# A change to a kernel

A Trainium2 kernel in Tile for eight cores. Each change is traced through the code before it is run; then its result is given, and at the end why.

## The inputs

From the reference program:

~~~python
D_MODEL = 1024
BATCH = 1
SEQ = 512
DEPTH = 1
N_META = 16
BLOCK_Q = 128
A_HEADS = 8
A_HEAD_DIM = 64
A_WIDTH = A_HEADS * A_HEAD_DIM
IDX_HEADS = 8
IDX_DIM = 64
TOPK_MAX = 256
B_HEADS = 8
B_NOPE = 64
B_ROPE = 32
B_V = 64
B_WIDTH = B_HEADS * B_V
Q_LORA = 256
KV_LORA = 128
ROPE_THETA = 10000.0
REL_BUCKETS = 32
REL_MAX_DIST = 128
D_MIX = A_WIDTH + B_WIDTH
IN_SPLITS = (
    A_WIDTH,
    A_WIDTH,
    A_WIDTH,
    A_WIDTH,
    IDX_HEADS * IDX_DIM,
    IDX_DIM,
    IDX_HEADS,
    Q_LORA,
    KV_LORA,
    B_ROPE,
    B_WIDTH,
)
D_IN = sum(IN_SPLITS)
IN_OFFSETS = tuple(int(v) for v in np.cumsum(IN_SPLITS)[:-1])
ALPHA = (2.0 * DEPTH) ** 0.25
BETA = (8.0 * DEPTH) ** -0.25
LN_EPS = 1e-5
RMS_EPS = 1e-6
NEG = float(np.finfo(np.float32).min)
kernel_name = "hymba_dsa_mla_deepnorm"
_drawn_inputs = setup_float32
def setup_float32(seed: int = 0) -> dict:
    key = jax.random.key(0)
    ks = jax.random.split(key, 16)
    f32 = jnp.float32
    nrm = lambda k, shape: jax.random.normal(k, shape, dtype=f32)
    return {
        "x": nrm(ks[0], (BATCH, SEQ, D_MODEL)),
        "meta_tokens": nrm(ks[1], (N_META, D_MODEL)),
        "ln_emb_g": 1.0 + 0.02 * nrm(ks[2], (D_MODEL,)),
        "ln_emb_b": 0.02 * nrm(ks[3], (D_MODEL,)),
        "w_in": nrm(ks[4], (DEPTH, D_MODEL, D_IN)) * D_MODEL ** -0.5,
        "w_uq": nrm(ks[5], (DEPTH, Q_LORA, B_HEADS * (B_NOPE + B_ROPE))) * Q_LORA ** -0.5,
        "q_norm_g": 1.0 + 0.02 * nrm(ks[6], (DEPTH, Q_LORA)),
        "w_ukv": nrm(ks[7], (DEPTH, KV_LORA, B_HEADS * (B_NOPE + B_V))) * KV_LORA ** -0.5,
        "kv_norm_g": 1.0 + 0.02 * nrm(ks[8], (DEPTH, KV_LORA)),
        "rel_bias": 0.2 * nrm(ks[9], (REL_BUCKETS, A_HEADS)),
        "w_out": nrm(ks[10], (DEPTH, D_MIX, D_MODEL)) * (D_MIX ** -0.5) * BETA,
        "ln_post_g": 1.0 + 0.02 * nrm(ks[11], (DEPTH, D_MODEL)),
        "ln_post_b": 0.02 * nrm(ks[12], (DEPTH, D_MODEL)),
    }
def setup_float32(seed=0):
    import zlib
    import numpy as np
    out = dict(_drawn_inputs(seed))
    spreads = {}
    factors = {'ln_emb_g': 2.732,
     'ln_emb_b': 2.824,
     'q_norm_g': 8.0,
     'kv_norm_g': 8.0,
     'rel_bias': 8.0,
     'ln_post_g': 2.829,
     'ln_post_b': 2.887}
    for name, (base, spread) in spreads.items():
        noise = np.random.default_rng([zlib.crc32(name.encode()), seed]).standard_normal(out[name].shape)
        drawn = base * np.exp(spread * noise) if base else spread * noise
        out[name] = __import__('jax').numpy.asarray(drawn.astype(out[name].dtype))
    for name, factor in factors.items():
        out[name] = (out[name] * factor).astype(out[name].dtype)
    return out
def setup_inputs():
    return {k: jnp.asarray(v).astype(jnp.bfloat16) for k, v in setup_float32(0).items()}
~~~

## The kernel

This version passes the check below. Parts that the changes do not touch are left out, as marked.

~~~python
import math
from contextlib import ExitStack
import numpy as np
import ml_dtypes
import concourse.bass as bass
from concourse import mybir
from concourse.replica_groups import get_cc_xor_peer_info
BF = mybir.dt.bfloat16
F16 = mybir.dt.float16
F32 = mybir.dt.float32
ACT = mybir.ActivationFunctionType
OP = mybir.AluOpType
AX = mybir.AxisListType
NEGBIG = -1.0e30
NC8 = 8
NO = 624
ALPHA = 2.0 ** 0.25
SCALE_B = 96.0 ** -0.5
GROUPS = [list(range(8))]
def input_shard_spec():
    return {}
def _bucket(d):
    d = np.maximum(d, 0)
    df = np.maximum(d, 1).astype(np.float32)
    large = 16 + (np.log(df / np.float32(16)) / np.float32(math.log(8.0)) * np.float32(16)).astype(np.int32)
    return np.where(d < 16, d, np.minimum(large, 31))
def _tables():
# ... lines 28 to 41 left out
    inv = (10000.0 ** (-np.arange(0, 32, 2, dtype=np.float32) / np.float32(32))).astype(np.float32)
    rp = np.zeros((8, 128, 144), np.float32)
    for cc in range(8):
# ... lines 45 to 56 left out
    ident = np.eye(128, dtype=np.float32)
    selg = np.concatenate([selg * (half[:, None] == 0), selg * (half[:, None] == 1)], axis=1)
    cid = np.concatenate([i2, ident], axis=1)
# ... lines 60 to 62 left out
    bf = ml_dtypes.bfloat16
    return oh.astype(bf), cm, rp, mb.astype(bf), sw, selg.astype(bf), cid.astype(bf)
def kernel(tc, ins, outs):
    nc = tc.nc
# ... lines 67 to 71 left out
    d_sel = nc.inline_tensor(sel_np, name="k_sel")
    d_id = nc.inline_tensor(id_np, name="k_id")
    d_sw = nc.inline_tensor(sw_np, name="k_sw")
    x, meta = ins["x"], ins["meta_tokens"]
    w_in, w_uq, w_ukv, w_out = ins["w_in"], ins["w_uq"], ins["w_ukv"], ins["w_out"]
    out = outs[0]
    pid = nc.partition_id()
    with ExitStack() as es, tc.sbuf_pool(name="sb", bufs=1) as sb, \
         tc.psum_pool(name="pj", bufs=6) as ppj, \
         tc.psum_pool(name="sc", bufs=1) as psc:
        def pj(name):
            return ppj.tile([128, 512], F32, name=name, tag="pj")
        def sc(name):
            return psc.tile([128, 1024], F32, name=name, tag="sc")
        def dep(a, b):
            tc.add_manual_dep(a.ins, b.ins.name, mybir.DependencyInfo(mybir.DependencyClass.Sync, mybir.DependencyReason.DATA), reason="order")
        def warm(n, w=512):
            wscr = pj("wscr")
            for _ in range(n):
                nc.tensor.matmul(wscr[:, 0:w], wz[:, 0:128], wz[:, 0:w], start=True, stop=True)
        mm, tr, act, dve, pool = nc.tensor.matmul, nc.tensor.transpose, nc.scalar, nc.vector, nc.gpsimd
        wI = sb.tile([128, 8, 584], BF, name="wI")
        wIv = w_in[0, :, 2048:2632].rearrange("(c p) n -> p c n", p=128)
        gB = sb.tile([80, 1024], BF, name="gB")
        hx = sb.tile([80, 1024], BF, name="hx")
        cid = sb.tile([128, 192], BF, name="cid")
        brow = sb.tile([1, 1024], BF, name="brow")
        prow = sb.tile([3, 128], BF, name="prow")
        nc.sync.dma_start(out=hx[0:64, :], in_=x[0].rearrange("(j c) d -> c j d", c=8)[bass.ds(pid, 1)].rearrange("c j d -> (c j) d"))
        nc.scalar.dma_start(out=gB[:], in_=ins["ln_emb_g"].rearrange("(a b) -> a b", a=1).to_broadcast([80, 1024]))
        nc.scalar.dma_start(out=cid[:], in_=d_id[:, :])
        nc.scalar.dma_start(out=hx[64:80, :], in_=meta[:, :])
        nc.scalar.dma_start(out=brow[:], in_=ins["ln_emb_b"].rearrange("(a b) -> a b", a=1))
        i2, ident = cid[:, 0:64], cid[:, 64:192]
        nc.scalar.dma_start(out=prow[0:2, :], in_=ins["q_norm_g"][0].rearrange("(a b) -> a b", b=128))
        nc.scalar.dma_start(out=prow[2:3, :], in_=ins["kv_norm_g"][0].rearrange("(a b) -> a b", b=128))
        rb = sb.tile([128, 8], BF, name="rb")
        nc.scalar.dma_start(out=rb[:], in_=ins["rel_bias"][:, :].unsqueeze(0).to_broadcast([4, 32, 8]))
        nc.sync.dma_start(out=wI[:, 0:2], in_=wIv[:, 0:2])
        nc.sync.dma_start(out=wI[:, 2:8], in_=wIv[:, 2:8])
        wfull = w_in[0].rearrange("(c p) n -> p c n", p=128)
        cm = sb.tile([128, 256], F32, name="cm")
        nc.sync.dma_start(out=cm[:], in_=d_cm[bass.ds(pid, 1)].rearrange("c p f -> (c p) f"))
        wC = sb.tile([128, 8, 416], BF, name="wC")
        nc.sync.dma_start(out=wC[:], in_=wfull[:, :, 2632:3048])
        def wslice(dst, base):
            return nc.sync.dma_start(out=dst, in_=wfull[:, :, base:base + 512].rearrange("p c (h n) -> p c h n", h=8)[:, :, bass.ds(pid, 1), :].rearrange("p c h n -> p c (h n)"))
        late1, lateb, late2, wod = [], [], [], []
        rp = sb.tile([128, 144], F32, name="rp")
        late1.append(nc.sync.dma_start(out=rp[:], in_=d_rp[bass.ds(pid, 1)].rearrange("c p f -> (c p) f")))
        rpq, rpk = rp[:, 0:64], rp[:, 64:144]
        wuq = sb.tile([128, 2, 768], BF, name="wuq")
        wKQ = sb.tile([128, 8, 128], BF, name="wKQ")
        wVa = sb.tile([128, 8, 64], BF, name="wVa")
        wG = sb.tile([128, 8, 128], BF, name="wG")
        wukv = sb.tile([128, 1024], BF, name="wukv")
        mb = sb.tile([128, 128], BF, name="mb")
        late1.append(nc.sync.dma_start(out=mb[:], in_=d_mb[bass.ds(pid, 1)].rearrange("c p f -> (c p) f")))
        oh = sb.tile([128, NO], BF, name="oh")
        late1.append(nc.sync.dma_start(out=oh[:], in_=d_oh[bass.ds(pid, 1)].rearrange("c p f -> (c p) f")))
        late1.append(wslice(wKQ[:, :, 0:64], 512))
        late1.append(wslice(wKQ[:, :, 64:128], 0))
        late1.append(nc.sync.dma_start(out=wukv[:], in_=w_ukv[0]))
        late1.append(nc.sync.dma_start(out=wuq[:], in_=w_uq[0].rearrange("(c p) n -> p c n", p=128)))
        late1.append(wslice(wVa[:], 1024))
        late2.append(wslice(wG[:, :, 0:64], 1536))
        late2.append(wslice(wG[:, :, 64:128], 3048))
        swp = sb.tile([128, 256], F32, name="swp")
        late2.append(nc.sync.dma_start(out=swp[:], in_=d_sw[:, :]))
        selg = sb.tile([128, 1024], BF, name="selg")
        late2.append(nc.sync.dma_start(out=selg[:], in_=d_sel[:, :]))
        wO = sb.tile([128, 8, 1024], BF, name="wO")
        for k in (4, 5, 6, 7, 0, 1, 2, 3):
            wod.append(nc.sync.dma_start(out=wO[:, k], in_=w_out[0, 128 * k:128 * k + 128]))
        lng = sb.tile([128, 2, 256], BF, name="lng")
        for k, nm_ in enumerate(("ln_post_g", "ln_post_b")):
            wod.append(nc.sync.dma_start(out=lng[:, k, :], in_=ins[nm_][0].rearrange("(a d) -> a d", a=4).unsqueeze(1).to_broadcast([4, 32, 256])))
        wz = sb.tile([128, 512], BF, name="wz")
        nc.vector.memset(wz[:], 0.0)
        ones = sb.tile([1, 80], BF, name="ones")
        nc.vector.memset(ones[:], 1.0)
        epsv = sb.tile([128, 4], F32, name="epsv")
        nc.vector.memset(epsv[:, 2:3], -1.0)
        eps = sb.tile([128, 2], F32, name="eps")
        nc.vector.memset(eps[:, 0:1], 1e-5)
        nc.vector.memset(eps[:, 1:2], 1e-5 / ALPHA ** 2)
        nc.vector.memset(epsv[:, 0:1], -0.5)
        nc.vector.memset(epsv[0:64, 1:2], 1.0)
        nc.vector.memset(epsv[64:128, 1:2], 0.125)
        kig = sb.tile([128, 8, 64], F16, name="kig")
        hTg = sb.tile([128, 8, 8, 64], F16, name="hTg")
        kag = sb.tile([64, 8, 528], F16, name="kag")
        qag = sb.tile([64, 8, 64], F16, name="qag")
        gg = sb.tile([128, 8, 64], F16, name="gg")
        vng = sb.tile([128, 8, 4, 64], F16, name="vng")
        vmg = sb.tile([128, 8, 64], F16, name="vmg")
        kbg = sb.tile([128, 8, 2, 64], F16, name="kbg")
        czg = sb.tile([128, 4, 128], F16, name="czg")
        yg = [sb.tile([128, 8, 256], BF, name="yg0"), sb.tile([128, 8, 256], BF, name="yg1")]
        nc.vector.memset(vmg[:], 0.0)
        cc = es.enter_context(tc.collective(replica_groups=GROUPS, sems=8, shared_outs=[
            kig[:], hTg[:], kag[:], qag[:], gg[:], vng[:], vmg[64:80], kbg[:], czg[:], yg[0][:], yg[1][:]]))
        s_ki, s_h, s_ka, s_va, s_kb, s_g, *s_y = cc.sems
        def send(sem, dst, src, inc=0, **kw):
            return inc + cc.remote_dma_broadcast_einops(dst, src, remote_sem=sem, **kw)
        ET = mybir.EngineType
        order = es.enter_context(ExitStack())
        order.enter_context(tc.manual_schedule(engines={ET.PE, ET.DVE, ET.Activation, ET.Pool}))
        rbx = sb.tile([128, 528], BF, name="rbx")
        pool.memset(rbx[:], 0.0)
        PMA = sb.tile([128, 8, 64], F16, name="PMA")
        PMB = sb.tile([128, 8, 64], F16, name="PMB")
        qaz = sb.tile([64, 4, 8, 2, 16], F16, name="qaz")
        pool.memset(qaz[:], 0.0)
        pool.memset(PMB[:], 0.0)
        id16 = sb.tile([128, 128], F16, name="id16")
        st = sb.tile([80, 2, 6], F32, name="st")
        mv = sb.tile([80, 2], F32, name="mv")
        rstd = sb.tile([80, 2], F32, name="rstd")
        xg = sb.tile([80, 1024], F16, name="xg")
        for i in range(2):
            dve.bn_stats(st[:, i, :], hx[:, 512 * i:512 * i + 512])
        pool.tensor_tensor(xg[:, 0:512], hx[:, 0:512], gB[:, 0:512], OP.mult)
        dve.bn_aggr(mv[:], st[:])
        act.activation(rstd[:, 0:1], mv[:, 1:2], ACT.Abs_reciprocal_sqrt, bias=eps[0:80, 0:1])
        act.activation(rstd[:, 1:2], mv[:, 1:2], ACT.Exp, scale=0.0)
        dve.tensor_tensor(xg[:, 512:1024], hx[:, 512:1024], gB[:, 512:1024], OP.mult)
        for a in range(4):
            ps_ = slice(32 * a, 32 * a + 32)
            pool.tensor_copy(rbx[ps_].rearrange("b (g w) -> b g w", w=132)[:, :, 0:128].rearrange("b g (h q) -> b g h q", q=16)[:, :, :, a],
                             rb[ps_].unsqueeze(1).to_broadcast([32, 4, 8]))
        dve.tensor_copy(id16[:], ident)
        d1 = sb.tile([80, 80], F16, name="d1")
        d2 = sb.tile([80, 80], F16, name="d2")
        dve.tensor_scalar(d1[:], id16[0:80, 0:80], rstd[:, 0:1], None, OP.mult)
        dve.tensor_scalar(d2[:], d1[:], mv[:, 0:1], -1.0, OP.mult, OP.mult)
        hT = sb.tile([128, 8, 64], F16, name="hT")
        hmx = sb.tile([128, 8, 80], F16, name="hmx")
        pzs = [pj("pz0"), pj("pz1")]
        pzv = [p_[:, 0:320].rearrange("p (c n) -> p c n", c=4) for p_ in pzs]
        warm(16)
        for c in range(8):
            mm(pzv[c // 4][:, c % 4, :], brow[0:1, 128 * c:128 * c + 128], ones[:], start=(c % 4 == 0), stop=False, skip_group_check=True)
        for i in range(2):
            for k in range(4):
                c = 4 * i + k
                cs = slice(128 * c, 128 * c + 128)
                mm(pzv[i][:, k, :], xg[:, cs], d1[:], start=False, stop=False, skip_group_check=True)
            for k in range(4):
                c = 4 * i + k
                cs = slice(128 * c, 128 * c + 128)
                mm(pzv[i][:, k, :], gB[:, cs], d2[:], start=False, stop=True, skip_group_check=True)
            cs = slice(4 * i, 4 * i + 4)
            if i == 0:
                act.copy(hT[:, cs], pzv[i][:, :, 0:64])
                act.copy(hmx[:, cs, 64:80], pzv[i][:, :, 64:80])
            else:
                dve.tensor_copy(hT[:, cs], pzv[i][:, :, 0:64])
                dve.tensor_copy(hmx[:, cs, 64:80], pzv[i][:, :, 64:80])
        pk = pj("pk")
        for c in range(8):
            for s0 in (0, 64):
                mm(pk[s0:s0 + 64, 0:64], wI[:, c, 512:576], hT[:, c, :], start=(c == 0), stop=(c == 7))
        ki = sb.tile([128, 64], F16, name="ki")
        kev = dve.tensor_scalar(ki[:], pk[:, 0:64], 0.125, None, OP.mult)
        inc = send(s_ki, kig[:], ki[:], repeat="R p f -> S p R f")
        cc.wait_inc(s_ki, inc, acquire=[kig[:]])
        inc = send(s_h, hTg[:], hT[:], repeat="R p c f -> S p R c f")
        cc.wait_inc(s_h, inc, acquire=[hTg[:]])
        for d in late1:
            dep(d, kev)
        pw = pj("pw")
        wiv = wI[:, :, 576:584].rearrange("p c (a b) -> p c b a", b=2)
        for h2 in range(2):
            for c in range(8):
                mm(pw[64 * h2:64 * h2 + 64, 0:4], hT[:, c, :], wiv[:, c, h2, :], start=(c == 0), stop=(c == 7))
        wv = sb.tile([128, 4], F32, name="wv")
        act.mul(wv[:], pw[:, 0:4], 8.0 ** -0.5)
        wsel = sb.tile([128, 4, 64], F16, name="wsel")
# ... lines 251 to 256 left out
        qi = sb.tile([128, 4, 64], F16, name="qi")
        act.copy(qi[:].rearrange("p a b -> p (a b)"), pq[:, 0:256])
        pool.tensor_copy(hmx[:, :, 0:64], hT[:])
        wkr = sb.tile([128, 8, 32], BF, name="wkr")
# ... lines 261 to 265 left out
        parT = sb.tile([128, 4], F32, name="parT")
        act.copy(parT[:, 0:3], pTb[:, 0:3])
        act.mul(parT[:, 3:4], parT[:, 2:3], SCALE_B)
        gkv = parT[:, 2:3]
        rr = sb.tile([128, 4, 512], F16, name="rr")
# ... lines 271 to 282 left out
        def latent(c0, c1):
            for c in range(c0, c1):
                mm(pc[0:80, 0:384], hmx[:, c, :], wC[:, c, 0:384], start=(c == 0), stop=(c == 7))
# ... lines 286 to 296 left out
        s = sb.tile([128, 256], F32, name="s")
        dve.tensor_tensor(s[:], psS[:, 0:256], cm, OP.add)
        lst = sb.tile([128, 112], F32, name="lst")
        s2 = sb.tile([128, 256], F32, name="s2")
        def rounds():
            for i in range(14):
                cur = s if i == 0 else s2
                yield dve.max(lst[:, 8 * i:8 * i + 8], cur[:])
                if i < 13:
                    yield dve.match_replace(s2[:], lst[:, 8 * i:8 * i + 8], cur[:], -3.0e38)
        chain = rounds()
        def top(n):
            for _ in range(n):
                next(chain, None)
        sq = sb.tile([80, 256], F16, name="sq")
        ss = sb.tile([80, 8], F32, name="ss")
        act.activation(sq[:, 0:128], pc[0:80, 256:384], ACT.Square, scale=128.0 ** -0.5, accum_out=ss[:, 1:2])
        act.activation(sq[:], pc[0:80, 0:256], ACT.Square, scale=1.0 / 16, accum_out=ss[:, 0:1])
        for k in (1, 0):
            pool.tensor_scalar(ss[:, 2 + k:3 + k], ss[:, k:k + 1], 1e-6, None, OP.add)
            pool.tensor_tensor(ss[:, 4 + k:5 + k], ss[:, 2 + k:3 + k], epsv[0:80, 0:1], OP.pow)
        kps = sb.tile([128, 80], F32, name="kps")
        act.copy(kps[:], pkp[:, 0:80])
        cz = sb.tile([80, 256], F16, name="cz")
        vn = sb.tile([80, 128], F16, name="vn")
        kbo = sb.tile([128, 2, 64], F16, name="kbo")
        kbm = sb.tile([128, 2, 16], F16, name="kbm")
        act.mul(vn[:], pc[0:80, 256:384], ss[:, 5:6])
        pool.tensor_tensor(kbo[:, 1, :], kps[:, 0:64], rpk[:, 0:64], OP.mult)
        pool.tensor_tensor(kbm[:, 1, :], kps[:, 64:80], rpk[:, 64:80], OP.mult)
        bt = sb.tile([128, 576], BF, name="bt")
        pbx = sc("pb")
        pb, pbm = pbx[:, 0:512], pbx[:, 512:1024]
        for G in range(4):
            mm(pb, rbx[:, 128 * G:128 * G + 128], oh[:, 112 - 32 * G:624 - 32 * G].rearrange("b (k i r) -> b k r i", k=4, i=16), start=(G == 0), stop=False)
        mm(pbx[:, 384:512], ident, mb[:], start=False, stop=True)
        for G in range(4):
            mm(pbm[:, 0:64].rearrange("p (k s) -> p k s", s=16), rbx[:, 128 * G:128 * G + 128],
# ... lines 335 to 338 left out
        def head_qk(c0, c1):
            for c in range(c0, c1):
                mm(pkq[:], wKQ[:, c, :], hTg[:, :, c, :], start=(c == 0), stop=(c == 7))
        head_qk(0, 2)
        tr(pctv[:, 2, :], vn[:], id16[0:80, 0:80])
        kbev = act.copy(kbo[:, 0, :], pctv[:, 2, 0:64])
        act.copy(kbm[:, 0, :], pctv[:, 2, 64:80])
        inc = send(s_kb, kbg[:], kbo[:], repeat="R p a f -> S p R a f")
        wuqh = wuq[:].rearrange("p c (h d) -> p c h d", h=8)
        wuqx = wuq[:].rearrange("p c (h d) -> p (c h) d", h=8)
        wqr = sb.tile([128, 2, 8, 32], BF, name="wqr")
        wqrx = wqr[:].rearrange("p c h d -> p (c h) d")
        pool.tensor_copy(wqrx[:, :, 0:16], wuqx[:, :, 80:96])
        pool.tensor_copy(wqrx[:, :, 16:32], wuqx[:, :, 64:80])
        for kt in range(4):
            inc = send(s_kb, czg[:, kt, :], vn[16 * kt:16 * kt + 16, :], inc, repeat="R p f -> S (R p) f")
        cc.wait_inc(s_kb, inc, acquire=[kbg[:], czg[:]])
        act.mul(cz[:], pc[0:80, 0:256], ss[:, 4:5])
        act.copy(bt[:, 64:576], pb)
        act.copy(bt[:, 0:64], pbm[:, 0:64])
# ... lines 359 to 361 left out
        wukT = sb.tile([128, 4, 128], BF, name="wukT")
        head_qk(2, 5)
        for p in range(4):
            for h2 in range(2):
                tr(pwtb[64 * h2:64 * h2 + 64, p, :], wukvh[:, 2 * p + h2, 0:64], ident)
        tr(pctv[:, 0, :], cz[:, 0:128], id16[0:80, 0:80])
        tr(pctv[:, 1, :], cz[:, 128:256], id16[0:80, 0:80])
        cqT = sb.tile([128, 2, 64], F16, name="cqT")
        act.copy(wukT[:], pwtb)
        top(9)
        for i in range(2):
            dve.tensor_scalar(cqT[:, i, :], pctv[:, i, 0:64], parT[:, i:i + 1], None, OP.mult)
        head_qk(5, 8)
        pkm = pj("pkm")
        for c in range(8):
            mm(pkm[0:64, 0:16], wKQ[:, c, 0:64], hmx[:, c, 64:80], start=(c == 0), stop=(c == 7))
        kq = sb.tile([128, 528], F16, name="kq")
        vaT = sb.tile([128, 528], F16, name="vaT")
        act.mul(kq[:, 0:512], pkq[:], epsv[:, 1:2])
        kaev = act.copy(kq[0:64, 512:528], pkm[0:64, 0:16])
        for d in late2:
            dep(d, kaev)
        inc = send(s_ka, kag[:], kq[0:64, :], repeat="R p f -> S p R f")
        inc = send(s_ka, qag[:], kq[64:128, 0:512], inc, rearrange="R p (S f) -> S p R f")
        cc.wait_inc(s_ka, inc, acquire=[kag[:], qag[:]])
        pqn = pj("pqn")
        for p in range(4):
# ... lines 389 to 391 left out
        qn = sb.tile([128, 4, 64], F16, name="qn")
# ... lines 393 to 399 left out
        def head_v(k0, k1):
            for k in range(k0, k1):
                for e in range(2):
                    mm(pva[64 * e:64 * e + 64, 0:512], wVa[:, 2 * k + e, :], hTg[:, :, 2 * k + e, :], start=(k == 0), stop=(k == 3))
# ... lines 404 to 412 left out
        qps = sb.tile([128, 4, 8, 16], F16, name="qps")
# ... lines 414 to 419 left out
        ql = sb.tile([128, 4, 8, 16], F16, name="ql")
        for h2 in range(2):
# ... lines 422 to 424 left out
        def keys(v, kts):
            return v[:, :, 0:16 * kts].rearrange("d r (k i) -> d k r i", i=16)
        def soft(name, g, src, nm):
            n = 16 + 128 * (g + 1)
            P = sb.tile([128, 528], F16, name="P" + name, tag="P", bufs=4)
            l = sb.tile([128, 2], F32, name="l" + name, tag="l", bufs=4)
            act.activation(P[:, 0:n], src, ACT.Exp, bias=nm[:, 0:1], accum_out=l[:, 0:1])
            dg = sb.tile([128, 128], F16, name="dg" + name, tag="dg", bufs=4)
            return P, dg, l
        def inv(Pd):
            P, dg, l = Pd
            dve.reciprocal(l[:, 1:2], l[:, 0:1])
            dve.tensor_scalar(dg[:], id16[:], l[:, 1:2], None, OP.mult)
        def flip(g, P, dg, pt, pmeta):
            for kt in range(g + 1):
                mm(pt[:, 128 * kt:128 * kt + 128], P[:, 16 + 128 * kt:144 + 128 * kt], dg[:], start=True, stop=True)
            mm(pmeta, P[:, 0:16], dg[:], start=True, stop=True)
        def out_T(eng, PT, g, pt):
            o = PT[:, 0:g + 1, :, 16 * g:16 * g + 16]
            i = pt[:, 0:128 * (g + 1)].rearrange("p (k h j) -> p k h j", k=g + 1, h=8)
            if eng == 1:
                dve.tensor_copy(o, i)
            else:
                act.copy(o, i)
        PTB = sb.tile([128, 4, 8, 64], F16, name="PTB")
        def room(name, g):
            n = 128 * (g + 1)
            if g == 3:
                t = sc(name)
                return t[:, 496:512], t[:, 512:1024], t[:, 496:1024]
            t = pj(name)
            return t[:, 0:16], t[:, 16:16 + n], t[:, 0:16 + n]
        def b_scores(g):
            tm, tk, ta = room("sB", g)
            n = 128 * (g + 1)
            lq = ql[:, g].rearrange("p h j -> p (h j)")
            lp = qps[:, g].rearrange("p h j -> p (h j)")
            mm(tm, lq, kbm[:, 0, :], start=True, stop=False, skip_group_check=True)
            mm(tm, lp, kbm[:, 1, :], start=False, stop=True, skip_group_check=True)
            mm(tk, lq, keys(kbg[:, :, 0], g + 1), start=(g == 3), stop=False, skip_group_check=True)
            mm(tk, lp, keys(kbg[:, :, 1], g + 1), start=False, stop=False, skip_group_check=True)
            mm(tk[:, n - 128:n], ident, mb, start=False, stop=True, skip_group_check=True)
            return ta
        def b_max(g):
            nm = sb.tile([128, 1], F32, name="nmB", tag="nm", bufs=4)
            dve.tensor_reduce(nm[:], qs[g], AX.X, OP.max, negate=True)
            return soft("B", g, qs[g], nm)
        def b_flip(g, Pd):
            pt = pj("ptB")
            flip(g, Pd[0], Pd[1], pt, pm[64:80, 128 * g:128 * g + 128])
            out_T(0, PTB, g, pt)
        vas = sb.tile([128, 4, 64], F16, name="vas")
        vam = sb.tile([16, 64], F16, name="vam")
        def va_send():
            pvt = pj("pvt")
            pvv = pvt[:, 0:320].rearrange("p (k d) -> p k d", d=64)
            for kt in range(4):
                mm(pvv[:, kt, :], vaT[:, 128 * kt:128 * kt + 128], i2, start=True, stop=True)
            mm(pvv[0:16, 4, :], vaT[:, 512:528], i2, start=True, stop=True)
            act.copy(vas[:], pvv[:, 0:4, :])
            vaev = act.copy(vam[:], pvv[0:16, 4, :])
            for d in wod[:4]:
                dep(d, vaev)
        def pinv(Pd):
            P, dg, l = Pd
            pool.tensor_tensor(l[:, 1:2], l[:, 0:1], epsv[:, 2:3], OP.pow)
            pool.tensor_scalar(dg[:], id16[:], l[:, 1:2], None, OP.mult)
        slot = {}
        def a_scores(g):
            if g == 0:
                t = pj("sA01")
                slot[0] = t[:, 0:16], t[:, 16:144], t[:, 0:144]
                slot[1] = t[:, 144:160], t[:, 160:416], t[:, 144:416]
            elif g > 1:
                slot[g] = room("sA", g)
            tm, tk, ta = slot[g]
            for p in range(4):
                for h2 in range(2):
                    h = 2 * p + h2
                    lq = qaz[:, g, h].rearrange("d a j -> d (a j)")
                    mm(tm[32 * p:32 * p + 32], lq, kag[:, h, 512:528], start=(h2 == 0 and g != 1), stop=False, skip_group_check=True)
            for h2 in range(2):
                for p in range(4):
                    h = 2 * p + h2
                    lq = qaz[:, g, h].rearrange("d a j -> d (a j)")
                    mm(tk[32 * p:32 * p + 32], lq, keys(kag[:, h, 0:512].rearrange("d (r i) -> d r i", r=8), g + 1), start=(h2 == 0 and g == 3), stop=False, skip_group_check=True)
        def a_bias(g):
            tm, tk, ta = slot[g]
            mm(tm, ident, bt[:, 16 * (3 - g):16 * (3 - g) + 16], start=False, stop=True, skip_group_check=True)
            mm(tk, ident, bt[:, 64 + 128 * (3 - g):576], start=False, stop=False, skip_group_check=True)
        qaz2 = qaz[:].rearrange("d g (p b) a j -> d b a p g j", b=2)
        def rcp(Pd):
            dve.reciprocal(Pd[2][:, 1:2], Pd[2][:, 0:1])
        def adiag(Pd):
            act.mul(Pd[1][:], id16[:], Pd[2][:, 1:2])
        qs = [b_scores(0), b_scores(1), b_scores(2)]
        p0 = b_max(0)
# ... lines 522 to 526 left out
        top(1)
        qs.append(b_scores(3))
        p3 = b_max(3)
        for p_ in (p0, p1, p2):
# ... lines 531 to 535 left out
        for h2 in range(2):
            pool.tensor_copy(qaz2[:, h2, h2], qag[:].rearrange("d (p b) (g j) -> d b p g j", b=2, g=4)[:, h2])
        inc = send(s_va, vng[:], vas[:], repeat="R p k f -> S p R k f")
        inc = send(s_va, vmg[64:80], vam[:], inc, repeat="R p f -> S p R f")
        cc.wait_inc(s_va, inc, acquire=[vng[:], vmg[64:80]])
        pool.memset(PMA[:], 0.0)
        top(27)
        a_scores(0)
        a_bias(0)
        a_scores(1)
        a_bias(1)
        a_scores(2)
        a_bias(2)
        pm = pj("pmB")
        b_flip(0, p0)
        adiag(p3)
        pgt = pj("pgt")
        for c in range(8):
            mm(pgt[:], wG[:, c, :], hTg[:, :, c, :], start=(c == 0), stop=(c == 7))
        th = sb.tile([128, 512], F32, name="th")
        act.activation(th[:], pgt[:], ACT.Tanh, scale=0.5)
        gs = sb.tile([128, 512], F16, name="gs")
        b_flip(1, p1)
        pO = pj("pO")
        mm(pO[:, 0:112], swp[:, 0:128], lst[:], start=True, stop=True)
        a_scores(3)
        b_flip(2, p2)
        a_bias(3)
        b_flip(3, p3)
        act.copy(PMB[64:80].rearrange("p h (g j) -> p g h j", g=4), pm[64:80, :].rearrange("p (g h j) -> p g h j", g=4, h=8))
        ob = sb.tile([128, 4, 64], F32, name="ob")
        mix = sb.tile([128, 8, 64], F16, name="mix")
        mrg = sb.tile([128, 112], F32, name="mrg")
        dve.tensor_tensor(mrg[:], lst[:, ::-1], pO[:, 0:112], OP.max)
        thr = sb.tile([128, 1], F32, name="thr")
        dve.tensor_reduce(thr[:], mrg[:], AX.X, OP.min)
        mneg = sb.tile([128, 256], BF, name="mneg")
        dve.tensor_scalar(mneg[:], s[:], thr[:, 0:1], NEGBIG, OP.is_lt, OP.mult)
        gev = dve.scalar_tensor_tensor(gs[:], th[:], 1.0, pgt[:], OP.add, OP.mult)
        for d in wod[4:]:
            dep(d, gev)
        inc = send(s_g, gg[:], gs[:], rearrange="R p (S f) -> S p R f")
        cc.wait_inc(s_g, inc, acquire=[gg[:]])
        for g in (3, 2, 1, 0):
            tk = slot[g][1]
            n = 128 * (g + 1)
            for hf in range(2):
                m = min(256, n - 256 * hf)
                if m > 0:
                    mm(tk[:, 256 * hf:256 * hf + m], selg[:, 512 * hf + 128 * g:512 * hf + 128 * g + 128],
                       mneg[:, 0:m], start=False, stop=True, skip_group_check=True)
        PTA = sb.tile([128, 4, 8, 64], F16, name="PTA")
        Pd = {}
        nms = {}
        def a_max(g):
            nms[g] = sb.tile([128, 1], F32, name="nmA", tag="nm", bufs=4)
            dve.tensor_reduce(nms[g][:], slot[g][2], AX.X, OP.max, negate=True)
        def a_exp(g):
            Pd[g] = soft("A", g, slot[g][2], nms[g])
        pctx = pj("pctx")
        pcv = pctx[:].rearrange("p (h j) -> p h j", h=8)
        mm(pctx[:], vn[:], PMB[0:80].rearrange("p h j -> p (h j)"), start=True, stop=False)
        for kt in range(4):
            mm(pcv[:, :, 16 * kt:64], czg[:, kt, :], PTB[:, kt, :, 16 * kt:64], start=False, stop=(kt == 3))
        a_max(3)
        a_exp(3)
        a_max(2)
        a_exp(2)
        a_max(1)
        a_max(0)
        a_exp(1)
        a_exp(0)
        ctx = sb.tile([128, 8, 64], F16, name="ctx")
        act.mul(ctx[:].rearrange("p a b -> p (a b)"), pctx[:], gkv)
        for g in (3, 2, 1, 0):
            inv(Pd[g])
        warm(4)
        ggv = gg[:].rearrange("p (a b) j -> p b a j", a=4)
        gtm = [sb.tile([128, 4, 64], F16, name="gta"), sb.tile([128, 4, 64], F16, name="gtb")]
        for ab in (0, 1):
            for h2 in range(2):
                pool.tensor_copy(gtm[ab][64 * h2:64 * h2 + 64], ggv[64 * ab:64 * ab + 64, h2])
        pmh = [pj("pmA0"), pj("pmA1")]
        pts = {}
        def a_flip(g):
            pts[g] = pj("ptA")
            flip(g, Pd[g][0], Pd[g][1], pts[g], pmh[g < 2][64:80, 128 * (g % 2):128 * (g % 2) + 128])
        def pma_copy(H):
            act.copy(PMA[64:80, :, 32 - 32 * H:64 - 32 * H].rearrange("p h (g j) -> p g h j", g=2),
                     pmh[H][64:80, 0:256].rearrange("p (g h j) -> p g h j", g=2, h=8))
        def resid(H, pout):
            b0 = 32 - 32 * H
            for i in range(4):
                for c in range(2):
                    mm(pout[32 * i:32 * i + 32, 128 * c:128 * c + 128], hT[:, 2 * i + c, b0:b0 + 32], id16[:], start=(c == 0), stop=False, skip_group_check=True)
        def pv(H):
            poa = pj("poa")
            b0 = 32 - 32 * H
            for kt in range(4 - 2 * H):
                lo = max(b0, 16 * kt)
                for p in range(4):
                    for h2 in range(2):
                        h = 2 * p + h2
                        mm(poa[64 * h2:64 * h2 + 64, 32 * p + lo - b0:32 * p + 32], vng[:, h, kt, :], PTA[:, kt, h, lo:b0 + 32],
                           start=(kt == 0 and p == 0), stop=False, skip_group_check=True)
            for p in range(4):
                for h2 in range(2):
                    h = 2 * p + h2
                    mm(poa[64 * h2:64 * h2 + 64, 32 * p:32 * p + 32], vmg[:, h, :], PMA[:, h, b0:b0 + 32], start=False, stop=True, skip_group_check=True)
            dve.scalar_tensor_tensor(mix[:, 0:4, b0:b0 + 32], poa[:, 0:128].rearrange("p (a j) -> p a j", a=4), 0.5 / ALPHA, gtm[0][:, :, b0:b0 + 32], OP.mult, OP.mult)
        def proj(H, pout, ks):
            b0 = 32 - 32 * H
            for k in ks:
                for i in range(4):
                    mm(pout[32 * i:32 * i + 32, 0:256], mix[:, k, b0:b0 + 32], wO[:, k, 256 * i:256 * i + 256], start=False, stop=(k == 3), skip_group_check=True)
        def norm(H, pout):
            so = sb.tile([128, 6], F32, name=f"so{H}")
            mo = sb.tile([128, 4], F32, name=f"mo{H}")
            me = sb.tile([128, 4], F32, name=f"me{H}")
            y1 = sb.tile([128, 256], F32, name=f"y1{H}")
            yo = sb.tile([128, 256], BF, name=f"yo{H}")
            pst = pj("pst")
            dve.bn_stats(so[:], pout[:, 0:256])
            dve.bn_aggr(mo[:, 0:2], so[:])
            dve.scalar_tensor_tensor(mo[:, 1:2], mo[:, 0:1], mo[:, 0:1], mo[:, 1:2], OP.mult, OP.add)
            mm(pst[:, 0:2], swp[:, 128:256], mo[:, 0:2], start=True, stop=True)
            dve.tensor_scalar(me[:, 2:3], pst[:, 0:1], pst[:, 0:1], pst[:, 1:2], OP.mult, OP.subtract)
            act.activation(me[:, 3:4], me[:, 2:3], ACT.Abs_reciprocal_sqrt, scale=-1.0, bias=eps[:, 1:2])
            dve.scalar_tensor_tensor(y1[:], pout[:, 0:256], pst[:, 0:1], lng[:, 0, :], OP.subtract, OP.mult)
            dve.scalar_tensor_tensor(yo[:], y1[:], me[:, 3:4], lng[:, 1, :], OP.mult, OP.add)
            return yo
        ov = out[0].rearrange("(j c) (a d) -> a j c d", c=8, a=4)
        def deliver(H, yo):
            b0 = 32 - 32 * H
            for arm in tc.SwitchCoreId(engines=[ET.Pool, ET.SP, ET.Activation][:2 + H], n=128):
                r = arm.logical % 8
                to = get_cc_xor_peer_info(arm.logical, r)
                cc.remote_dma(yg[H][:, r, :], yo[:], remote_sem=s_y[H], pid=to.peer_pid, routing_id=to.peer_routing_id, dma_engine_mask=to.peer_dma_mask)
                if r == 0:
                    total = sum(bin(get_cc_xor_peer_info(arm.logical + q, q).peer_dma_mask).count("1") for q in range(8))
                    cc.wait_inc(s_y[H], total, acquire=[yg[H][:]])
                for a_ in range(4):
                    eng = (nc.sync, nc.scalar)[H * a_ % 2]
                    ps_ = slice(32 * a_, 32 * a_ + 32)
                    if r == 0:
                        eng.dma_start(out=ov[a_, b0:b0 + 32], in_=yg[H][ps_])
                    else:
                        eng.dma_start(out=ov[a_, b0:b0 + 32, r], in_=yo[ps_])
        po = [sc("pout0"), pj("pout1")]
        a_flip(3)
        warm(1)
        a_flip(2)
        resid(0, po[0])
        a_flip(1)
        a_flip(0)
        out_T(1, PTA, 3, pts[3])
        out_T(0, PTA, 2, pts[2])
        pob = pj("pob")
        for p in range(4):
            for h2 in range(2):
                mm(pob[64 * h2:64 * h2 + 64, 64 * p:64 * p + 64], wukvh[:, 2 * p + h2, 64:128], ctx[:, 2 * p + h2, :], start=True, stop=True)
        pma_copy(0)
        act.mul(ob[:].rearrange("p a b -> p (a b)"), pob[:, 0:256], 0.5 / ALPHA)
        pool.tensor_tensor(mix[:, 4:8, :], ob[:], gtm[1][:], OP.mult)
        out_T(1, PTA, 1, pts[1])
        out_T(0, PTA, 0, pts[0])
        pma_copy(1)
        act.activation(epsv[:, 3:4], eps[:, 1:2], ACT.Abs_reciprocal_sqrt)
        resid(1, po[1])
        pv(0)
        proj(0, po[0], (4, 5, 6, 7))
        pv(1)
        proj(0, po[0], (0, 1, 2, 3))
        proj(1, po[1], (4, 5, 6, 7))
        yo0 = norm(0, po[0])
        proj(1, po[1], (0, 1, 2, 3))
        order.close()
        deliver(0, yo0)
        with tc.manual_schedule(engines={ET.PE, ET.DVE, ET.Activation, ET.Pool}):
            yo1 = norm(1, po[1])
        deliver(1, yo1)
~~~

## The check

Each version is built for the chip and then run in the instruction-level simulator with its race detector on. The run must end, and the outputs must be finite and agree with the reference within bounds. A version can fail by a data race, a semaphore race, a deadlock, NaN or inf, wrong values, a read of memory that it has not written, or a refusal by the build. The simulator fills memory that was never written with NaN and refuses most reads of bytes that still belong to an earlier tile. Tile gives a tile its slot at its first write; tiles of one tag take their slots in the order in which the code first writes them, while other ready work may be reordered; a deadlock over slots is found when the kernel is built.

## Change 1, to the kernel above

~~~diff
--- before.py
+++ after.py
@@ -97,17 +97,17 @@
         cid = sb.tile([128, 192], BF, name="cid")
         brow = sb.tile([1, 1024], BF, name="brow")
         prow = sb.tile([3, 128], BF, name="prow")
+        nc.sync.dma_start(out=wI[:, 0:2], in_=wIv[:, 0:2])
         nc.sync.dma_start(out=hx[0:64, :], in_=x[0].rearrange("(j c) d -> c j d", c=8)[bass.ds(pid, 1)].rearrange("c j d -> (c j) d"))
         nc.scalar.dma_start(out=gB[:], in_=ins["ln_emb_g"].rearrange("(a b) -> a b", a=1).to_broadcast([80, 1024]))
-        nc.scalar.dma_start(out=cid[:], in_=d_id[:, :])
         nc.scalar.dma_start(out=hx[64:80, :], in_=meta[:, :])
         nc.scalar.dma_start(out=brow[:], in_=ins["ln_emb_b"].rearrange("(a b) -> a b", a=1))
+        nc.scalar.dma_start(out=cid[:], in_=d_id[:, :])
         i2, ident = cid[:, 0:64], cid[:, 64:192]
         nc.scalar.dma_start(out=prow[0:2, :], in_=ins["q_norm_g"][0].rearrange("(a b) -> a b", b=128))
         nc.scalar.dma_start(out=prow[2:3, :], in_=ins["kv_norm_g"][0].rearrange("(a b) -> a b", b=128))
         rb = sb.tile([128, 8], BF, name="rb")
         nc.scalar.dma_start(out=rb[:], in_=ins["rel_bias"][:, :].unsqueeze(0).to_broadcast([4, 32, 8]))
-        nc.sync.dma_start(out=wI[:, 0:2], in_=wIv[:, 0:2])
         nc.sync.dma_start(out=wI[:, 2:8], in_=wIv[:, 2:8])
         wfull = w_in[0].rearrange("(c p) n -> p c n", p=128)
         cm = sb.tile([128, 256], F32, name="cm")
@@ -140,9 +140,11 @@
         late2.append(nc.sync.dma_start(out=swp[:], in_=d_sw[:, :]))
         selg = sb.tile([128, 1024], BF, name="selg")
         late2.append(nc.sync.dma_start(out=selg[:], in_=d_sel[:, :]))
-        wO = sb.tile([128, 8, 1024], BF, name="wO")
+        wown = sb.tile([128, 1024], BF, name="wown")
+        late2.append(nc.sync.dma_start(out=wown[:], in_=w_out[0].rearrange("(k p) n -> k p n", p=128)[bass.ds(pid, 1)].rearrange("k p n -> (k p) n")))
+        wO = sb.tile([128, 8, 4, 258], BF, name="wO")
         for k in (4, 5, 6, 7, 0, 1, 2, 3):
-            wod.append(nc.sync.dma_start(out=wO[:, k], in_=w_out[0, 128 * k:128 * k + 128]))
+            wod.append(nc.sync.dma_start(out=wO[:, k, :, 0:256], in_=w_out[0, 128 * k:128 * k + 128].rearrange("p (a d) -> p a d", a=4)))
         lng = sb.tile([128, 2, 256], BF, name="lng")
         for k, nm_ in enumerate(("ln_post_g", "ln_post_b")):
             wod.append(nc.sync.dma_start(out=lng[:, k, :], in_=ins[nm_][0].rearrange("(a d) -> a d", a=4).unsqueeze(1).to_broadcast([4, 32, 256])))
@@ -169,8 +171,9 @@
         czg = sb.tile([128, 4, 128], F16, name="czg")
         yg = [sb.tile([128, 8, 256], BF, name="yg0"), sb.tile([128, 8, 256], BF, name="yg1")]
         nc.vector.memset(vmg[:], 0.0)
+        wsm = sb.tile([128, 8, 1], F32, name="wsm")
         cc = es.enter_context(tc.collective(replica_groups=GROUPS, sems=8, shared_outs=[
-            kig[:], hTg[:], kag[:], qag[:], gg[:], vng[:], vmg[64:80], kbg[:], czg[:], yg[0][:], yg[1][:]]))
+            kig[:], hTg[:], kag[:], qag[:], gg[:], vng[:], vmg[64:80], kbg[:], czg[:], wsm[:], yg[0][:], yg[1][:]]))
         s_ki, s_h, s_ka, s_va, s_kb, s_g, *s_y = cc.sems
         def send(sem, dst, src, inc=0, **kw):
             return inc + cc.remote_dma_broadcast_einops(dst, src, remote_sem=sem, **kw)
@@ -185,6 +188,7 @@
         pool.memset(qaz[:], 0.0)
         pool.memset(PMB[:], 0.0)
         id16 = sb.tile([128, 128], F16, name="id16")
+        dve.tensor_copy(id16[:], ident)
         st = sb.tile([80, 2, 6], F32, name="st")
         mv = sb.tile([80, 2], F32, name="mv")
         rstd = sb.tile([80, 2], F32, name="rstd")
@@ -200,7 +204,6 @@
             ps_ = slice(32 * a, 32 * a + 32)
             pool.tensor_copy(rbx[ps_].rearrange("b (g w) -> b g w", w=132)[:, :, 0:128].rearrange("b g (h q) -> b g h q", q=16)[:, :, :, a],
                              rb[ps_].unsqueeze(1).to_broadcast([32, 4, 8]))
-        dve.tensor_copy(id16[:], ident)
         d1 = sb.tile([80, 80], F16, name="d1")
         d2 = sb.tile([80, 80], F16, name="d2")
         dve.tensor_scalar(d1[:], id16[0:80, 0:80], rstd[:, 0:1], None, OP.mult)
@@ -549,16 +552,24 @@
         pm = pj("pmB")
         b_flip(0, p0)
         adiag(p3)
+        wsu = sb.tile([128, 1], F32, name="wsu")
+        act.activation(wown[:], wown[:], ACT.Copy, scale=1.0 / 1024, accum_out=wsu[:])
         pgt = pj("pgt")
         for c in range(8):
             mm(pgt[:], wG[:, c, :], hTg[:, :, c, :], start=(c == 0), stop=(c == 7))
         th = sb.tile([128, 512], F32, name="th")
         act.activation(th[:], pgt[:], ACT.Tanh, scale=0.5)
         gs = sb.tile([128, 512], F16, name="gs")
+        gev = dve.scalar_tensor_tensor(gs[:], th[:], 1.0, pgt[:], OP.add, OP.mult)
+        for d in wod[4:]:
+            dep(d, gev)
+        inc = send(s_g, gg[:], gs[:], rearrange="R p (S f) -> S p R f")
+        inc = send(s_g, wsm[:], wsu[:], inc, repeat="R p f -> S p R f")
+        cc.wait_inc(s_g, inc, acquire=[gg[:], wsm[:]])
         b_flip(1, p1)
+        a_scores(3)
         pO = pj("pO")
         mm(pO[:, 0:112], swp[:, 0:128], lst[:], start=True, stop=True)
-        a_scores(3)
         b_flip(2, p2)
         a_bias(3)
         b_flip(3, p3)
@@ -571,11 +582,6 @@
         dve.tensor_reduce(thr[:], mrg[:], AX.X, OP.min)
         mneg = sb.tile([128, 256], BF, name="mneg")
         dve.tensor_scalar(mneg[:], s[:], thr[:, 0:1], NEGBIG, OP.is_lt, OP.mult)
-        gev = dve.scalar_tensor_tensor(gs[:], th[:], 1.0, pgt[:], OP.add, OP.mult)
-        for d in wod[4:]:
-            dep(d, gev)
-        inc = send(s_g, gg[:], gs[:], rearrange="R p (S f) -> S p R f")
-        cc.wait_inc(s_g, inc, acquire=[gg[:]])
         for g in (3, 2, 1, 0):
             tk = slot[g][1]
             n = 128 * (g + 1)
@@ -594,40 +600,35 @@
             Pd[g] = soft("A", g, slot[g][2], nms[g])
         pctx = pj("pctx")
         pcv = pctx[:].rearrange("p (h j) -> p h j", h=8)
-        mm(pctx[:], vn[:], PMB[0:80].rearrange("p h j -> p (h j)"), start=True, stop=False)
         for kt in range(4):
-            mm(pcv[:, :, 16 * kt:64], czg[:, kt, :], PTB[:, kt, :, 16 * kt:64], start=False, stop=(kt == 3))
-        a_max(3)
-        a_exp(3)
-        a_max(2)
-        a_exp(2)
-        a_max(1)
-        a_max(0)
-        a_exp(1)
-        a_exp(0)
+            mm(pcv[:, :, 16 * kt:64], czg[:, kt, :], PTB[:, kt, :, 16 * kt:64], start=(kt == 0), stop=False, skip_group_check=True)
+        mm(pctx[:], vn[:], PMB[0:80].rearrange("p h j -> p (h j)"), start=False, stop=True)
+        warm(3)
         ctx = sb.tile([128, 8, 64], F16, name="ctx")
-        act.mul(ctx[:].rearrange("p a b -> p (a b)"), pctx[:], gkv)
-        for g in (3, 2, 1, 0):
-            inv(Pd[g])
-        warm(4)
         ggv = gg[:].rearrange("p (a b) j -> p b a j", a=4)
         gtm = [sb.tile([128, 4, 64], F16, name="gta"), sb.tile([128, 4, 64], F16, name="gtb")]
         for ab in (0, 1):
             for h2 in range(2):
                 pool.tensor_copy(gtm[ab][64 * h2:64 * h2 + 64], ggv[64 * ab:64 * ab + 64, h2])
-        pmh = [pj("pmA0"), pj("pmA1")]
+        for h2 in range(4):
+            pool.tensor_copy(wO[:, :, h2, 256:257], wsm[:])
+        pma = pj("pmA")
         pts = {}
         def a_flip(g):
             pts[g] = pj("ptA")
-            flip(g, Pd[g][0], Pd[g][1], pts[g], pmh[g < 2][64:80, 128 * (g % 2):128 * (g % 2) + 128])
+            flip(g, Pd[g][0], Pd[g][1], pts[g], pma[64:80, 128 * (g ^ 2):128 * (g ^ 2) + 128])
         def pma_copy(H):
             act.copy(PMA[64:80, :, 32 - 32 * H:64 - 32 * H].rearrange("p h (g j) -> p g h j", g=2),
-                     pmh[H][64:80, 0:256].rearrange("p (g h j) -> p g h j", g=2, h=8))
+                     pma[64:80, 256 * H:256 * H + 256].rearrange("p (g h j) -> p g h j", g=2, h=8))
+        avg = sb.tile([128, 1], F16, name="avg")
+        pool.memset(avg[:], 1.0 / 1024)
         def resid(H, pout):
             b0 = 32 - 32 * H
             for i in range(4):
                 for c in range(2):
                     mm(pout[32 * i:32 * i + 32, 128 * c:128 * c + 128], hT[:, 2 * i + c, b0:b0 + 32], id16[:], start=(c == 0), stop=False, skip_group_check=True)
+            for c in range(8):
+                mm(pout[:, 256:257], hT[:, c, b0:b0 + 32].unsqueeze(1).to_broadcast([128, 4, 32]), avg[:], start=False, stop=False, skip_group_check=True)
         def pv(H):
             poa = pj("poa")
             b0 = 32 - 32 * H
@@ -647,21 +648,18 @@
             b0 = 32 - 32 * H
             for k in ks:
                 for i in range(4):
-                    mm(pout[32 * i:32 * i + 32, 0:256], mix[:, k, b0:b0 + 32], wO[:, k, 256 * i:256 * i + 256], start=False, stop=(k == 3), skip_group_check=True)
+                    mm(pout[32 * i:32 * i + 32, 0:257], mix[:, k, b0:b0 + 32], wO[:, k, i, 0:257], start=False, stop=(k == ks[-1]), skip_group_check=True)
         def norm(H, pout):
-            so = sb.tile([128, 6], F32, name=f"so{H}")
-            mo = sb.tile([128, 4], F32, name=f"mo{H}")
+            sq2 = sb.tile([128, 256], F16, name=f"sq2{H}")
             me = sb.tile([128, 4], F32, name=f"me{H}")
             y1 = sb.tile([128, 256], F32, name=f"y1{H}")
             yo = sb.tile([128, 256], BF, name=f"yo{H}")
             pst = pj("pst")
-            dve.bn_stats(so[:], pout[:, 0:256])
-            dve.bn_aggr(mo[:, 0:2], so[:])
-            dve.scalar_tensor_tensor(mo[:, 1:2], mo[:, 0:1], mo[:, 0:1], mo[:, 1:2], OP.mult, OP.add)
-            mm(pst[:, 0:2], swp[:, 128:256], mo[:, 0:2], start=True, stop=True)
-            dve.tensor_scalar(me[:, 2:3], pst[:, 0:1], pst[:, 0:1], pst[:, 1:2], OP.mult, OP.subtract)
-            act.activation(me[:, 3:4], me[:, 2:3], ACT.Abs_reciprocal_sqrt, scale=-1.0, bias=eps[:, 1:2])
-            dve.scalar_tensor_tensor(y1[:], pout[:, 0:256], pst[:, 0:1], lng[:, 0, :], OP.subtract, OP.mult)
+            act.activation(sq2[:], pout[:, 0:256], ACT.Square, scale=1.0 / 16, accum_out=me[:, 0:1])
+            mm(pst[:, 0:1], swp[:, 128:256], me[:, 0:1], start=True, stop=True)
+            dve.tensor_scalar(me[:, 1:2], pout[:, 256:257], pout[:, 256:257], 1e-5 / ALPHA ** 2, OP.mult, OP.subtract)
+            act.activation(me[:, 3:4], pst[:, 0:1], ACT.Abs_reciprocal_sqrt, scale=-1.0, bias=me[:, 1:2])
+            dve.scalar_tensor_tensor(y1[:], pout[:, 0:256], pout[:, 256:257], lng[:, 0, :], OP.subtract, OP.mult)
             dve.scalar_tensor_tensor(yo[:], y1[:], me[:, 3:4], lng[:, 1, :], OP.mult, OP.add)
             return yo
         ov = out[0].rearrange("(j c) (a d) -> a j c d", c=8, a=4)
@@ -674,41 +672,46 @@
                 if r == 0:
                     total = sum(bin(get_cc_xor_peer_info(arm.logical + q, q).peer_dma_mask).count("1") for q in range(8))
                     cc.wait_inc(s_y[H], total, acquire=[yg[H][:]])
-                for a_ in range(4):
-                    eng = (nc.sync, nc.scalar)[H * a_ % 2]
-                    ps_ = slice(32 * a_, 32 * a_ + 32)
-                    if r == 0:
-                        eng.dma_start(out=ov[a_, b0:b0 + 32], in_=yg[H][ps_])
-                    else:
-                        eng.dma_start(out=ov[a_, b0:b0 + 32, r], in_=yo[ps_])
+                    ygv = yg[H][:]
+                    for a_ in range(0, 4, 2):
+                        (nc.sync, nc.scalar)[H * a_ // 2].dma_start(out=ov[a_:a_ + 2, b0:b0 + 32], in_=yg[H][32 * a_:32 * a_ + 64])
         po = [sc("pout0"), pj("pout1")]
+        for g in (3, 2, 1, 0):
+            a_max(g)
+        a_exp(3)
+        a_exp(2)
+        inv(Pd[3])
+        inv(Pd[2])
+        act.mul(ctx[:].rearrange("p a b -> p (a b)"), pctx[:], gkv)
+        a_exp(1)
         a_flip(3)
-        warm(1)
         a_flip(2)
-        resid(0, po[0])
-        a_flip(1)
-        a_flip(0)
         out_T(1, PTA, 3, pts[3])
         out_T(0, PTA, 2, pts[2])
+        pma_copy(0)
+        a_exp(0)
         pob = pj("pob")
         for p in range(4):
             for h2 in range(2):
                 mm(pob[64 * h2:64 * h2 + 64, 64 * p:64 * p + 64], wukvh[:, 2 * p + h2, 64:128], ctx[:, 2 * p + h2, :], start=True, stop=True)
-        pma_copy(0)
-        act.mul(ob[:].rearrange("p a b -> p (a b)"), pob[:, 0:256], 0.5 / ALPHA)
+        inv(Pd[1])
+        dve.tensor_scalar(ob[:].rearrange("p a b -> p (a b)"), pob[:, 0:256], 0.5 / ALPHA, None, OP.mult)
         pool.tensor_tensor(mix[:, 4:8, :], ob[:], gtm[1][:], OP.mult)
+        inv(Pd[0])
+        resid(0, po[0])
+        a_flip(1)
+        pv(0)
+        a_flip(0)
+        resid(1, po[1])
         out_T(1, PTA, 1, pts[1])
         out_T(0, PTA, 0, pts[0])
         pma_copy(1)
         act.activation(epsv[:, 3:4], eps[:, 1:2], ACT.Abs_reciprocal_sqrt)
-        resid(1, po[1])
-        pv(0)
-        proj(0, po[0], (4, 5, 6, 7))
+        proj(0, po[0], (0, 1, 2, 3, 4, 5, 6, 7))
         pv(1)
-        proj(0, po[0], (0, 1, 2, 3))
         proj(1, po[1], (4, 5, 6, 7))
+        proj(1, po[1], (0, 1, 2, 3))
         yo0 = norm(0, po[0])
-        proj(1, po[1], (0, 1, 2, 3))
         order.close()
         deliver(0, yo0)
         with tc.manual_schedule(engines={ET.PE, ET.DVE, ET.Activation, ET.Pool}):
~~~

### Trace

1. The diff in order.
- Prologue DMAs: `wI[:, 0:2]` goes first on sync, `cid` later on scalar.
- New `wown` [128,1024] BF, its load appended to `late2`. `wO` becomes [128,8,4,258], loads fill `0:256`.
- New `wsm` [128,8,1] F32 in `shared_outs`.
- The `id16` copy moves ahead of `bn_stats`.
- New `wsu`, accumulated by an ACT Copy over `wown`. `gev`, the `wod[4:]` deps, the `s_g` sends and the wait move up; `wsm` joins `s_g`. `a_scores(3)` and `pO` swap.
- `pctx` accumulates in another order; the a_max/a_exp/inv calls move; `warm(3)` replaces `warm(4)`.
- Pool writes `wO[..., 256:257]`; one `pma` bank replaces two; new `avg`; `resid` and `proj` also make column 256.
- `norm` uses Square sums and column 256.
- `deliver`: only `r == 0` writes `out`, by two DMAs per half.
- The tail is reordered.

2. Prologue: does a read precede its writer? `i2, ident` still follows the `cid` load, `dve.tensor_copy(id16[:], ident)` waits for that load, and `wI` is allocated above. It only costs time on DVE. Closed.

3. The mean weights. Core R loads rows 128R to 128R+127 (`bass.ds(pid, 1)`). `act.activation(wown[:], wown[:], ACT.Copy, scale=1.0/1024, accum_out=wsu[:])` gives `wsu[p]` = mean of row 128R+p, in fp32, all in SBUF. The broadcast `"R p f -> S p R f"` puts it at `wsm[p, R, 0]`. The four Pool copies put [128,8,1] into `wO[:, :, a, 256:257]` for a = 0..3. So `wO[p,k,a,256]` is the mean of row 128k+p, the row that the load of slot k holds. All 257 columns read are written: 0..255 by DMA, 256 by Pool; column 257 is never read. A row is 516 bytes, the DMA writes 512 and Pool bytes 512-513. No overlap.

4. Can the waits around `wown` form a ring? Its load waits for `kaev`, an ACT copy far before the ACT Copy that reads it. `wod[4:]` waits for `gev`, which needs `th`, `pgt`, `wG` and `hTg`, none from `wod`. Pool's copies into `wO` may be ordered after the loads, but `gev` needs no Pool work after them. No ring.

5. Semaphore `s_g`. `inc = send(s_g, gg...)`, then `inc = send(s_g, wsm[:], wsu[:], inc, ...)`, one `wait_inc` with the sum and both acquires. Could part of one plus all of the other meet it? The wait is for the full total and no other send uses `s_g`, so only both together satisfy it. `gtm` and the `wO` copies come after it. Closed.

6. PSUM tag `pj`, six slots, in code order. After `a_scores(2)`: sA01, sA2. Then pmB makes 3, ptB 4 and freed, pgt 4 until `gev`. ptB for g=1 comes and goes; pO 4; ptB for 2 and 3 make 5 at most. The PMB copy frees pmB, `mrg` frees pO. pctx makes 3, wscr 4. In the tail `a_exp(2)` frees sA2 and `ctx` frees pctx; then sA01, ptA3, pma, ptA2 = 4. Two out_T calls free two, `a_exp(0)` frees sA01. Then pma, pob; then pma, ptA1, poa, ptA0, pout1 = 5 at most. Then poa, then pst. Never above six, and each release precedes the new writer in code order. `sc`: sB3 is read by `p3` before `a_scores(3)`; sA3 is last read by `a_exp(3)`, before `resid(0)`. Tags P, l, dg and nm have four slots, and the B tiles' last uses precede the A tiles'. No slot deadlock.

7. Single bank `pma`. Block `g ^ 2`: g=3→1, 2→0, 1→3, 0→2. H=0 reads columns 0:256 as g=2,3; H=1 reads 256:512 as g=0,1, matching PMA columns 32:64 and 0:32. Does the later `start=True` spoil earlier blocks? The Trainium skill's PSUM page says it clears bits over bank × quadrant, not data; every block is one matmul, so nothing later accumulates on it. Survives.

8. `pctx`: kt=0 covers `pcv[:, :, 0:64]`, all 512 columns, with start. kt=1..3 add to 16kt:64, then `vn` × `PMB` adds everywhere. Same sum.

9. Column 256 of `pout`. In `resid`, i=0..3 with c=0 start each quadrant's bits cleared; c=1 fills columns 128:256; then `pout[:, 256:257]`, c=0 with start=False, finds clear bits and overwrites, and c=1..7 add. Stationary [128,4,32] has 128 columns, so row 32i+j gets token j; moving `avg` is [128,1] = 1/1024. `proj` adds `mix` × mean weight. `proj(1)` sets stop at k=7 and later continues to k=3 with start=False; the same page says last_mm has no effect on hardware, and `skip_group_check=True` lifts the group check. All eight k are added. Width 257 fp32 is 1028 bytes, one bank.

10. `norm`. Square with scale 1/16 sums to the block's mean square. `swp[:, 128:256]` is built in `_tables`, left out, but it earlier combined per-block means and mean squares the same way. `me[:,1]` = mean² − eps. The activation gets −E2 + mean² − eps = −(var+eps); the function takes the absolute value, as its name and the former unshifted use with a positive argument allow: 1/sqrt(var+eps). `y1` subtracts column 256. The tensor_scalar has one PSUM tensor input, and pointer scalars do not count by the PSUM page. `me` columns 0, 1, 3 are all written before being read.

11. Tail data. `pv(0)` with b0=32: kt=0 and kt=1 read columns 32:64, kt=2 32:64, kt=3 48:64, written by out_T of g=2 and 3; `PMA[..., 32:64]` by `pma_copy(0)`. `pv(1)` reads kt=0,1, columns 0:32 and 16:32, after out_T 1 and 0. ACT, DVE and PE each meet only earlier producers: `inv(Pd[1])` after `a_exp(1)`, `ob` after `pob`, `inv(Pd[0])` after `a_exp(0)`. Consistent.

12. `deliver`. The DMA lies inside `if r == 0`, after the wait. `ov[a_:a_+2, b0:b0+32]` is [2,32,8,256]; `yg[H][32a:32a+64]` is [64,8,256], partition 32a+j, so order and count (131072) agree. Are unlike ranks accepted? `rb[:]` [128,8] is loaded from [4,32,8], so a split partition dim is. The four-dim DRAM side is new; no printed line bounds it, and the Trainium skill does not say. Queues: H=1 gives sync for a_=0 and scalar for a_=2, and Activation is in the H=1 engine list; H=0 uses sync only. Other cores no longer write their own rows, but before they wrote only those while core 0 wrote all, so the full result was already core 0's.

13. Space grows by roughly 3 KiB (`wown` 2048, two `sq2` 512 each), and printed large tiles stand far under 208 KiB. No fault was found. Riskiest new access: column 256, closed by the start=(c == 0) in each quadrant and the `wsm` acquire; the residual doubt is a build refusal of the four-dim output DMA. The forecast is a pass.

Verdict before the run: it passes the check (chance of passing: 80 in 100).

### Result

The version was refused by the build.

~~~text
AssertionError: matmul: the stationary operand (lhsT) lowers to [[512, 128], [0, 4], [1, 32]], which must be a [K, M] pattern with exactly one free dimension (got 3 dims including the partition dim); slice or rearrange lhsT so its free dims merge (the compiler back end: "RHS AP can only have one free dimension")
~~~

## Trying a fix

The message refuses a matmul whose lhsT lowers to [[512, 128], [0, 4], [1, 32]]. Tile `hT` has 8 * 64 = 512 elements a row, so 512 is its partition step. The pair [0, 4] is `.unsqueeze(1).to_broadcast([128, 4, 32])`, and [1, 32] is `b0:b0 + 32`. A step of 0 cannot merge with a step of 1, so two free dims remain where the stationary operand may have one. Change 1 added that operand to `resid`. A repair must still put each token's mean into all four 32-partition blocks of column 256. Four matmuls with `hT[:, c, b0:b0 + 32]`, one per block, supply this without another tile or copy, in the form that `resid` already uses for columns 0:256. No other printed stationary operand is broadcast.

~~~diff
--- before.py
+++ after.py
@@ -629,5 +629,6 @@
                     mm(pout[32 * i:32 * i + 32, 128 * c:128 * c + 128], hT[:, 2 * i + c, b0:b0 + 32], id16[:], start=(c == 0), stop=False, skip_group_check=True)
             for c in range(8):
-                mm(pout[:, 256:257], hT[:, c, b0:b0 + 32].unsqueeze(1).to_broadcast([128, 4, 32]), avg[:], start=False, stop=False, skip_group_check=True)
+                for i in range(4):
+                    mm(pout[32 * i:32 * i + 32, 256:257], hT[:, c, b0:b0 + 32], avg[:], start=False, stop=False, skip_group_check=True)
         def pv(H):
             poa = pj("poa")
~~~

Each stationary operand now has one free dim of 32, and each quadrant's bits were cleared by its own start before column 256 is first written, so c=0 overwrites and c=1..7 add. No space is added; each `resid` issues 32 one-column matmuls in place of 8. What the refusal may have hidden is the closing `pctx` matmul without the group skip, the four-dim output DMA, and the negative argument of Abs_reciprocal_sqrt. None is a proven fault, so a pass is likelier. Chance of passing: 72 in 100.

The patched version stopped with an error in the simulator.

~~~text
concourse.bass_interp.WorkerFailure: Worker process crashed during simulation: 1 (exit code 1), 2 (exit code 1), 3 (exit code 1), 4 (exit code 1), 5 (exit code 1), 6 (exit code 1), 7 (exit code 1), 8 (exit code 1)
Worker 1 raised RuntimeError: I-890: start=False matmul into pctx_885 outside an open accumulation group in that PSUM bank (none started, already stopped, or the data belongs to another group): missing start=True?
(The other workers' errors are in this exception's `raised`, and on stderr.)
~~~

### A second try, on top of the first

The first fault is gone: all workers now build and reach the simulator, and one that it hid shows. Worker 1 refuses a start=False matmul into `pctx_885` outside an open accumulation group. Change 1 made the four `czg` matmuls the head of that sum, with start=(kt == 0), but gave all of them skip_group_check=True. Their start therefore opens no group that the check recognises, and the closing `vn` matmul, start=False without the flag, meets none. The former order opened the group with a checked start and passed the `czg` slices checked. The repair can let kt=0, which covers all 512 columns, open the group under the check. Dropping the flag from the `czg` matmuls does so; adding it to `vn` would only step round the check. Every other printed sum that begins with a skipped start keeps the flag throughout.

~~~diff
--- before.py
+++ after.py
@@ -602,5 +602,5 @@
         pcv = pctx[:].rearrange("p (h j) -> p h j", h=8)
         for kt in range(4):
-            mm(pcv[:, :, 16 * kt:64], czg[:, kt, :], PTB[:, kt, :, 16 * kt:64], start=(kt == 0), stop=False, skip_group_check=True)
+            mm(pcv[:, :, 16 * kt:64], czg[:, kt, :], PTB[:, kt, :, 16 * kt:64], start=(kt == 0), stop=False)
         mm(pctx[:], vn[:], PMB[0:80].rearrange("p h j -> p (h j)"), start=False, stop=True)
         warm(3)
~~~

The start at kt=0 now opens a group over the whole bank, the narrower slices add inside it as in the passing kernel, and `vn` closes it over all 512 columns. Nothing else writes that bank in between, and slots and sizes stay as they were. The remaining risks come later: the mid-sum stop in `proj(1)`, the negative argument of Abs_reciprocal_sqrt, and the output DMA, which at least got through the build. A pass is likelier than not. Chance of passing: 77 in 100.

The patched version passed the check.

The run confirms the two patches together; the patched version was not run on a chip. The split in `resid` cures the refusal: every block of column 256 still gets its residual mean, at the price of 32 matmuls in place of 8 per call. The second patch puts the `czg` matmuls back under the check, with the same operands, start and stop values and order of sums. It mends no wrong sum: the matmuls compute what they did before, and only the simulator's group check, which now follows the start, is satisfied. No part of the change is given up. Putting `vn` back first, with the checked start, would mend `pctx` too, but would take back its reordering.

## Why change 1 failed

For a matmul without a DoubleRow `perf_mode`, as here, the builder takes a stationary operand with one free dimension only, after merging; the one-dimension rule comes from its message. These two free dimensions merge only if the outer step equals the inner step times the inner count, here 32, and the repeat has step 0. Before the change, `resid` passed plain slices of `hT` and had no column 256.

The second rule is the simulator's: a checked start=False matmul needs a group opened by a start that the check follows. The former checked start of `vn` gave `pctx` that.

On a chip. The build refuses this version, so no program exists and nothing reaches a chip.

The trace in hindsight. Step 9 went wrong. It wrote "Stationary [128,4,32] has 128 columns, so row 32i+j gets token j" and checked only the element count, assuming that any access pattern with 128 elements serves as `lhsT`. Working out the steps would have shown two dimensions that cannot merge. Printed stationary operands gave the contrast: `hT[:, c, :]`, `mix[:, k, b0:b0 + 32]`, and `qaz[:, g, h].rearrange("d a j -> d (a j)")`, where the code merges its dimensions explicitly; the multi-dimensional patterns such as `keys(...)` stand on the moving side.

Step 8's sum is right, but it looked at the arithmetic alone and not at the flags: the diff gave all four kt matmuls `skip_group_check=True` and left the closing `vn` matmul without it, and the second run stopped there.

Step 13 named the output DMA as the residual doubt, which was the wrong place: the patched version keeps that DMA unchanged and passed. It also called column 256 closed, although the refused matmul is one that writes that column.

To carry over. When a change passes a broadcast or otherwise reshaped view as a matmul's stationary operand, write out its steps and counts and check that the free dimensions merge into one; a step-0 repeat in front of a 32-element run does not. When it reorders an accumulation, check also that the matmul with the start is followed by the group check wherever a later one of the sum is.
